# A change to a kernel

A Trainium2 kernel in raw Bass. Each change is traced through the code before it is run; then its result is given, and at the end why.

## The inputs

From the reference program:

~~~python
D_MODEL = 1024
BATCH = 1
SEQ = 512
DEPTH = 2
PLE_DIM = 256
N_EVEN = (DEPTH + 1) // 2
N_ODD = DEPTH // 2
A_WIDTH = D_MODEL // 2
A_GROUPS = 4
A_GROUP_DIM = A_WIDTH // A_GROUPS
A_CHUNK = 128
B_HEADS = 4
B_HEAD_DIM = (D_MODEL // 2) // B_HEADS
B_WIDTH = B_HEADS * B_HEAD_DIM
B_CONV = 4
B_CHUNK = 64
C_HEADS = 8
C_HEAD_DIM = D_MODEL // (2 * C_HEADS)
C_VALUE_DIM = 2 * C_HEAD_DIM
Q_BLOCK = 128
D_FF = 4 * D_MODEL
EVEN_IN = 2 * A_WIDTH + 4 * B_WIDTH + 2 * B_HEADS
NORM_EPS = 1e-6
RES_SCALE = 0.5
CHUNK = 64
CONV_DIM = D_MODEL // 2
CONV_WIDTH = 3
HG_HEADS = 4
HG_DK = 128
HG_DV = (D_MODEL // 2) // HG_HEADS
HG_FDIM = HG_HEADS * HG_DK
HG_WIDTH = HG_HEADS * HG_DV
SB_HEADS = 16
SB_HEAD_DIM = D_MODEL // SB_HEADS
SB_WIDTH = SB_HEADS * SB_HEAD_DIM
D_FF_2 = 4 * D_MODEL
N_EVEN_2 = (DEPTH + 1) // 2
N_ODD_2 = DEPTH // 2
AB_IN = 3 * CONV_DIM + 2 * HG_FDIM + 2 * HG_WIDTH
AB_MIX = CONV_DIM + HG_WIDTH
EPS = 1e-6
_drawn_inputs = setup_inputs
def setup_inputs(seed=0):
    out = dict(first_inputs(seed))
    for name, value in second_inputs(seed + 1).items():
        if name != "x":
            out[name + "_2"] = value
    return out
def setup_inputs(seed=0):
    import zlib
    import numpy as np
    out = dict(_drawn_inputs(seed))
    spreads = {}
    factors = {'gmlp_v_gain': 3.249,
     'attn_q_gain': 2.854,
     'attn_k_gain': 3.046,
     'ln_ple': 4.688,
     'norm_mix_2': 6.713,
     'norm_mlp_2': 46.01,
     'hg_norm_2': 200.0,
     'lb_logits_2': 8.0,
     'q_norm_2': 200.0,
     'k_norm_2': 200.0,
     'w_qkv_2': 8.0,
     'w_out_c_2': 8.0}
    for name, (base, spread) in spreads.items():
        noise = np.random.default_rng([zlib.crc32(name.encode()), seed]).standard_normal(out[name].shape)
        drawn = base * np.exp(spread * noise) if base else spread * noise
        out[name] = __import__('jax').numpy.asarray(drawn.astype(out[name].dtype))
    for name, factor in factors.items():
        out[name] = (out[name] * factor).astype(out[name].dtype)
    return out
~~~

## The kernel

This version passes the check below. Parts that the changes do not touch are left out, as marked.

~~~python
import math
from contextlib import ExitStack
import concourse.bass as bass
from concourse import mybir
F32 = mybir.dt.float32
F32R = mybir.dt.float32r
I32 = mybir.dt.int32
U32 = mybir.dt.uint32
ALU = mybir.AluOpType
ACT = mybir.ActivationFunctionType
AX_X = mybir.AxisListType.X
P = 128
T = 512
NT = T // P
D = 1024
ND = D // P
# ... lines 17 to 24 left out
        self.sem, self.names, self.n = sem, list(names), 0
# ... lines 26 to 30 left out
    def at(self, unit, name):
        return self.sem, unit * len(self.names) + self.names.index(name) + 1
# ... lines 33 to 35 left out
    rows, at = [], 0
# ... lines 37 to 49 left out
def program(nc: bass.Bass, dram, out, upto="end"):
    rows, col, n_tables = vector_rows()
    ctx = ExitStack()
    with ctx:
        def sb(name, shape, dt=F32):
            return ctx.enter_context(nc.sbuf_tensor(name, shape, dt))
        def sem(name):
            return ctx.enter_context(nc.semaphore(name))
# ... lines 58 to 65 left out
        sq = sb("sq", [P, 2, T])
        rb = sb("rb", [P, 2, T])
        tt = sb("tt", [P, 3, T])
        ident = sb("ident", [P, P])
        ones = sb("ones", [P, P])
# ... lines 71 to 86 left out
        ps = [ctx.enter_context(nc.psum_tensor(f"ps{i}", [P, T], F32)) for i in range(2)]
        pair = [ctx.enter_context(nc.psum_tensor(f"pair{i}", [P, 2, T], F32)) for i in range(3)]
# ... lines 89 to 154 left out
        def take(shape):
            n = int(math.prod(shape))
            a = arena[:, arena_at[0]:arena_at[0] + n]
            arena_at[0] += n
            assert arena_at[0] <= scratch_size, arena_at
            if len(shape) == 2:
                a = a.rearrange("p (a b) -> p a b", b=shape[1])
            if len(shape) == 3:
                a = a.rearrange("p (a b c) -> p a b c", b=shape[1], c=shape[2])
            return a
# ... lines 165 to 363 left out
        def setup_scalar(act):
# ... lines 365 to 369 left out
            nc.scalar.activation(neg_exp_a, gates_b[:, 0:4], ACT.Exp).then_inc(acted, 1)
            act.wait_ge(for_act, 1)
            nc.scalar.activation(small[:, 40:42], small[:, 38:40], ACT.Exp).then_inc(acted, 1)
            act.wait_ge(for_act, 2)
            nc.scalar.activation(small[:, 56:68], small[:, 44:56], ACT.Exp).then_inc(acted, 1)
# ... lines 375 to 400 left out
        def ada_product(v, layer, quarter, m):
            part, k = divmod(m, ND)
            acc, w = ada_acc[:, part, :], ada_w[:, m % 4, :]
# ... lines 404 to 412 left out
            if k == ND - 1:
                v.wait_ge(ada_read, 16 * quarter + (4 + 48 * layer + m + 1))
                nc.vector.tensor_copy(small[:, 36:37], ones[:, 0:1]).then_inc(ada_summed, 1)
        def ada_finish(v, layer):
            v.wait_ge(ada_turned, 6 * layer + 8)
            at = 48 * layer
            nc.vector.tensor_tensor(mod[:, at:at + 48], ps[6][:, 0:48], vt[:, col["ada_b_2"] + at:col["ada_b_2"] + at + 48],
                                    ALU.add).then_inc(mod_ready, 1)
# ... lines 421 to 425 left out
        def setup_vector(v):
# ... lines 427 to 436 left out
            nc.vector.tensor_copy(small[:, 33:34], ones[:, 0:1]).then_inc(consts_ready, 1)
# ... lines 438 to 463 left out
            nc.vector.tensor_copy(small[:, 34:35], ones[:, 0:1]).then_inc(for_act, 1)
# ... lines 465 to 469 left out
            nc.vector.tensor_copy(small[:, 35:36], ones[:, 0:1]).then_inc(for_act, 1)
# ... lines 471 to 474 left out
            link(nc.vector.tensor_tensor(small[:, 68:72], small[:, 56:60], small[:, 60:64], ALU.add))
            link(nc.vector.tensor_tensor(small[:, 68:72], small[:, 68:72], small[:, 64:68], ALU.add))
            link(nc.vector.reciprocal(small[:, 72:76], small[:, 68:72]))
            link(nc.vector.tensor_tensor(lb, small[:, 56:60], small[:, 72:76], ALU.mult))
            link(nc.vector.tensor_scalar(one_minus_lb, lb, -1.0, 1.0, ALU.mult, ALU.add))
# ... lines 480 to 485 left out
        norm_pe = Steps(sem("norm_pe"), ["sum"])
        norm_act = Steps(sem("norm_act"), [f"sq{k}" for k in range(ND)] + ["ln", "rstd"])
# ... lines 488 to 494 stand in the diff
        def normed(i):
# ... lines 496 to 509 stand in the diff
        def raw_low(v, i, k):
            if i in RAW_INTO:
                hi, lo = RAW_INTO[i]
                v.wait_ge(raw_hi, ND * (i - 1) + k + 1)
                nc.vector.scalar_tensor_tensor(out=lo[:, k, :], in0=h[:, k, :], scalar=norm_gain(i, k)[0],
                                               in1=hi[:, k, :].bitcast(F32), op0=ALU.mult, op1=ALU.subtract
                                               ).then_inc(raw_lo, 1)
        def norm_add(v, i, k):
# ... lines 518 to 524 stand in the diff
            if k >= 1:
# ... lines 526 to 531 stand in the diff
                              ("ln_mix_o", 0), ("ln_mlp", 8), ("ln_ple", 8)][i]
                c = col[name] + base + k
                return vt[:, c:c + 1], 0.0
            n = i - 6
            s = 24 * n + k
            return mod_gain[:, 8 * n + k:8 * n + k + 1], mod[:, s:s + 1]
# ... lines 538 to 543 stand in the diff
            nc.tensor.matmul(norm_bank(i)[:, :], ones[:, :], sq[:, 0, :], start=False, stop=True).then_inc(*norm_pe("sum"))
        def norm_root(act, i):
            act.wait_ge(*norm_pe.at(i, "sum"))
            nc.scalar.activation(rb[:, 1, :], norm_bank(i)[:, :], ACT.Ln, scale=1.0 / D, bias=eps_col
                                 ).then_inc(*norm_act("ln"))
            act.wait_ge(*norm_act.at(i, "ln"))
            nc.scalar.activation(rs[:, :], rb[:, 1, :], ACT.Exp, scale=-0.5).then_inc(*norm_act("rstd"))
# ... lines 551 to 575 left out
        def norm_vector(v, i):
# ... lines 577 to 579 left out
            v.wait_ge(*norm_act.at(i, "rstd"))
# ... lines 581 to 589 left out
        def add_chunk(v, q, j, n, gate, wide=False):
            v.wait_ge(*done(q, j))
            bank = ps[j] if wide else ps[j % 2]
            nc.vector.scalar_tensor_tensor(out=h[:, n, :], in0=bank[:, :], scalar=gate, in1=h[:, n, :],
                                           op0=ALU.mult, op1=ALU.add).then_inc(bank_free[j], 1)
# ... lines 595 to 602 left out
        def half_part(pe, name, half, n, places, mixed=None):
# ... lines 604 to 656 left out
        mlp_act = Steps(sem("mlp_act"), sum(([f"square{n}", f"hi{n}"] for n in range(8)), []))
# ... lines 658 to 686 left out
        def mlp_scalar(act, i, norm_before, next_norm):
            mid_hi, _ = mlp_tiles(i)[1]
            if norm_before in RAW_INTO:
                norm_root(act, norm_before)
            for u, q, quarter in mlp_quarters(act, i):
# ... lines 692 to 697 left out
                for n in range(8):
# ... lines 699 to 701 left out
                    nc.scalar.activation(tt[:, n % 3, :], relu[:, n % 2, :], ACT.Square).then_inc(*mlp_act(f"square{n}"))
# ... lines 703 to 711 left out
        def mlp_vector(v, i, layer2, norm_before, next_norm):
            mid_hi, mid_lo = mlp_tiles(i)[1]
            if norm_before in RAW_INTO:
                v.wait_ge(*norm_act.at(norm_before, "rstd"))
            if i == 0:
                for slot in range(4):
                    nc.vector.tensor_copy(small[:, 35:36], ones[:, 0:1]).then_inc(ada_read, 1)
                    v.wait_ge(ada_read, slot + 1)
                for slot in range(2):
                    nc.vector.tensor_copy(small[:, 35:36], ones[:, 0:1]).then_inc(ada_turned, 1)
                    v.wait_ge(ada_turned, slot + 1)
            for u, q, quarter in mlp_quarters(v, i):
                def beside(n):
                    if with_ada(i, quarter):
                        for m in ada_pieces_at(n):
                            ada_product(v, i, quarter, m)
# ... lines 728 to 757 left out
        ple_pe = Steps(sem("ple_pe"), ["p0", "p1"] + [f"proj{n}" for n in range(8)])
        ple_act = Steps(sem("ple_act"), ["p0", "p1"])
        ple_dve = Steps(sem("ple_dve"), [f"mul{n}" for n in range(8)] + ["add"])
# ... lines 761 to 763 left out
        def ple_tensor(pe, i, norm_before):
# ... lines 765 to 773 left out
            for n in range(8):
# ... lines 775 to 778 left out
                if n < 2:
                    pe.wait_ge(*ple_act.at(i, "p1"))
# ... lines 781 to 802 left out
        def ple_vector(v, i, norm_before, next_norm):
# ... lines 804 to 810 left out
            v.wait_ge(*norm_act.at(norm_before, "rstd"))
            logits(0)
            for n in range(8):
# ... lines 814 to 822 left out
                nc.vector.tensor_tensor(h[:, n, :], h[:, n, :], tt[:, n % 3, :], ALU.add).then_inc(ple_add, 1)
                if n >= 2:
                    norm_add(v, next_norm, n - 1)
# ... lines 826 to 831 stand in the diff
        def rsqrt(act, steps, unit, name, src, dst, tmp, scale):
            nc.scalar.activation(tmp, src, ACT.Ln, scale=scale, bias=eps_col).then_inc(*steps(f"{name}_ln"))
            act.wait_ge(*steps.at(unit, f"{name}_ln"))
            nc.scalar.activation(dst, tmp, ACT.Exp, scale=-0.5).then_inc(*steps(f"{name}_rs"))
# ... lines 836 to 839 left out
        gmlp_act = Steps(sem("gmlp_act"), ["sq", "v_ln", "v_rs", "nat", "hi"])
# ... lines 841 to 845 left out
        def gmlp_tensor(pe):
# ... lines 847 to 855 left out
            for g in range(4):
                gm_v = gm_vs[:, g % 2, :]
                pe.wait_ge(*freed(*gmlp_chunks(g)[1]))
                nc.tensor.matmul(ps[2][:, :], ones[:, :], gm_v, start=True, stop=True).then_inc(*gmlp_pe("mean"))
                front(g + 1, 0)
                pe.wait_ge(*gmlp_act.at(g, "sq"))
                nc.tensor.matmul(ps[3][:, :], ones[:, :], sq[:, 0, :], start=True, stop=True).then_inc(*gmlp_pe("var"))
# ... lines 863 to 874 left out
        def gmlp_scalar(act):
# ... lines 876 to 884 left out
            for g in range(4):
                act.wait_ge(*gmlp_dve.at(g, "xc"))
                nc.scalar.activation(sq[:, 0, :], gm_xc, ACT.Square).then_inc(*gmlp_act("sq"))
# ... lines 888 to 895 left out
        def gmlp_vector(v):
            for g in range(4):
# ... lines 898 to 900 left out
                nc.vector.scalar_tensor_tensor(out=gm_xc, in0=ps[2][:, :], scalar=-1.0 / P, in1=gm_v, op0=ALU.mult,
                                               op1=ALU.add).then_inc(*gmlp_dve("xc"))
                v.wait_ge(*gmlp_dve.at(g, "xc"))
                v.wait_ge(*gmlp_act.at(g, "v_rs"))
                nc.vector.tensor_tensor(gm_xc, gm_xc, rb[:, 0, :], ALU.mult).then_inc(*gmlp_dve("vn"))
                c = col["gmlp_v_gain"] + g
                v.wait_ge(*gmlp_pe.at(g, "mix"))
                nc.vector.scalar_tensor_tensor(out=blocks(gm_s), in0=blocks(ps[5][:, :]), scalar=vt[:, c:c + 1],
                                               in1=over_blocks(gmlp_bs[:, g, :]), op0=ALU.mult,
                                               op1=ALU.add).then_inc(*gmlp_dve("s"))
# ... lines 911 to 933 left out
        def gates_scalar(act):
# ... lines 935 to 943 left out
            nc.scalar.activation(ga_e, ga_e, ACT.Exp, scale=-1.0).then_inc(*gates_act("exp"))
            act.wait_ge(*gates_act.at(0, "exp"))
            nc.scalar.activation(ga_e, ga_e, ACT.Ln, bias=1.0).then_inc(*gates_act("ln"))
        def gates_first(v):
            v.wait_ge(*gates_pe.at(0, "turn"))
            logits = ps[5][:, 0:32].rearrange("p (b e) -> p b e", e=8)
            nc.vector.tensor_tensor(ga_x, logits[:, :, 4:8], gates_b[:, 4:8].unsqueeze(1).to_broadcast([P, NT, 4]),
                                    ALU.add).then_inc(*gates_dve("x"))
            nc.vector.tensor_copy(small[:, 37:38], ones[:, 0:1]).then_inc(*gates_dve("copy"))
        def gates_rest(v):
            v.wait_ge(*gates_act.at(0, "ln"))
            nc.vector.scalar_tensor_tensor(out=ga_x, in0=ga_x, scalar=0.0, in1=ga_e, op0=ALU.max,
                                           op1=ALU.add).then_inc(*gates_dve("sp"))
# ... lines 957 to 973 left out
        decay = dl_cols[:, 36:40]
# ... lines 975 to 986 left out
        delta_act = Steps(sem("delta_act"), ["kb", "kd", "vb"]
                          + sum(([f"y{l - 1}"] * (l > 1) + [f"p{l}"] for l in range(1, LEVELS)), []) + ["z", "y6", "w", "u"])
        delta_dve = Steps(sem("delta_dve"), ["decay", "x_i", "y_i", "at", "am1", "pt", "x", "y", "q_dec"]
# ... lines 990 to 1000 left out
        def delta_tensor(pe):
# ... lines 1002 to 1010 left out
            def k_sum(u):
# ... lines 1012 to 1014 left out
                nc.tensor.matmul(ps[6][:, :], ones[:, :], sq[:, 1, :], start=True, stop=True).then_inc(*dfront_pe("k_sum"))
            def q_sum(u):
# ... lines 1017 to 1019 left out
                nc.tensor.matmul(ps[7][:, :], ones[:, :], sq[:, 0, :], start=True, stop=True).then_inc(*dfront_pe("q_sum"))
            def o_sum(u):
                pe.wait_ge(*delta_out_act.at(u, "o_sq"))
                nc.tensor.matmul(ps[3][:, :], ones[:, :], dl_w, start=True, stop=True).then_inc(delta_o_sum, 1)
# ... lines 1024 to 1031 left out
            for u in range(4):
                def beside(place):
                    first, n = BESIDE.get(place, (0, 0))
                    for d in range(first, first + n, 2):
                        if u < 3:
                            dense(pe, quads["delta"] + u + 1, d // 8, x_hi, x_lo, ks=range(d % 8, d % 8 + 2))
                        else:
                            half_part(pe, "out_e", 0, d // 4, range(d % 4, d % 4 + 2), lambda k: gmlp_dve.at(k, "lo"))
# ... lines 1040 to 1060 left out
                beside("s0")
# ... lines 1062 to 1065 left out
                beside("s1")
                pe.wait_ge(*delta_act.at(u, "vb"))
                for l in range(1, LEVELS):
                    n = 2 ** l
                    pe.wait_ge(*delta_dve.at(u, f"am{l}"))
                    pe.wait_ge(*delta_dve.at(u, "x" if l == 1 else f"xm{l - 1}"))
# ... lines 1072 to 1080 stand in the diff
                    halved(4, dl_y, lambda b: packed(dl_p[:, b * 64:(b + 1) * 64], n), n, f"x{l}")
                    beside(f"b{l}")
                pe.wait_ge(*delta_dve.at(u, "xm6"))
                turned(5, dl_x, "turn6")
                beside("w")
# ... lines 1086 to 1105 left out
        def delta_scalar(act):
            def decays_first(u):
                act.wait_ge(*dfront_pe.at(u, "rows_g"))
                nc.scalar.activation(dl_eg, ps[2][:, :], ACT.Exp).then_inc(*dfront_act("eg"))
                act.wait_ge(*dfront_dve.at(u, "gc_col"))
                nc.scalar.activation(egcol, gccol, ACT.Exp).then_inc(*dfront_act("egc"))
            def decays_rest(u):
                act.wait_ge(*dfront_dve.at(u, "dt_arg"))
                nc.scalar.activation(dl_dt, dl_dt, ACT.Exp).then_inc(*dfront_act("dt"))
                act.wait_ge(*dfront_dve.at(u, "kd_arg"))
                nc.scalar.activation(kdcol, kdcol, ACT.Exp).then_inc(*dfront_act("kd_col"))
# ... lines 1117 to 1120 left out
            def squared(u, x):
                buf, c = {"q": (dl_q, 0), "k": (dl_k, 1)}[x]
                act.wait_ge(*dfront_act.at(u, f"{x}_s"))
                nc.scalar.activation(sq[:, c, :], buf, ACT.Square).then_inc(*dfront_act(f"{x}_sq"))
# ... lines 1125 to 1136 left out
            def o_high(u):
                act.wait_ge(*delta_out_dve.at(u, "o_g"))
                nc.scalar.activation(m_hi[:, 4 + u, :], tt[:, 0, :], ACT.Copy).then_inc(*delta_out_act("o_hi"))
# ... lines 1140 to 1150 left out
            for u in range(4):
# ... lines 1152 to 1161 left out
                scaled(dl_kb, ps[6], becol, "kb")
# ... lines 1163 to 1167 left out
                    o_root(u - 1)
                for l in range(1, LEVELS):
# ... lines 1170 to 1182 stand in the diff
                    if l == 6:
                        if u < 3:
# ... lines 1185 to 1202 left out
                nc.scalar.activation(dl_w, dl_o, ACT.Square).then_inc(*delta_out_act("o_sq"))
            o_root(3)
            o_high(3)
        def delta_vector(v):
# ... lines 1207 to 1258 left out
            def k_normal(u):
                v.wait_ge(*dfront_act.at(u, "k_rs"))
                nc.vector.tensor_tensor(dl_k, dl_k, rb[:, 1, :], ALU.mult).then_inc(*dfront_dve("k_n"))
# ... lines 1262 to 1288 left out
            for u in range(4):
# ... lines 1290 to 1295 left out
                nc.vector.tensor_copy(decay, blocks(dl_eg)[:, :, P - 1:P].rearrange("p b o -> p (b o)")
                                      ).then_inc(*delta_dve("decay"))
                nc.vector.tensor_copy(blocks(dl_x), over_blocks(ident[:, :])).then_inc(*delta_dve("x_i"))
                nc.vector.tensor_copy(blocks(dl_y), over_blocks(ident[:, :])).then_inc(*delta_dve("y_i"))
                v.wait_ge(*delta_pe.at(u, "kk"))
                front_own(u, "dtb")
                nc.vector.tensor_tensor(dl_at, ps[4][:, :], dl_dtb, ALU.mult).then_inc(*delta_dve("at"))
# ... lines 1303 to 1321 left out
                for l in range(1, LEVELS):
# ... lines 1323 to 1328 left out
                    nc.vector.tensor_tensor(left(dl_x, n), left(dl_x, n), packed(ps[4][:, 0:T // 2], n), ALU.add
                                            ).then_inc(*delta_dve(f"xm{l}"))
# ... lines 1331 to 1339 stand in the diff
                        if l == 5:
# ... lines 1341 to 1377 left out
        class Front:
            def __init__(self, name, out, q, k, v, nat):
                self.out, self.raw = out, name == "attn"
                self.quad, self.q, self.k, self.v, self.nat = name, q, k, v, nat
                self.q_summed, self.k_summed, self.v_turned = (sem(f"{name}_{x}") for x in ("q_sum", "k_sum", "v_turn"))
                self.q_rooted = Steps(sem(f"{name}_q_root"), ["sq", "q_ln", "q_rs"])
                self.k_rooted = Steps(sem(f"{name}_k_root"), ["sq", "k_ln", "k_rs"])
                self.v_nat, self.q_n, self.k_n = (sem(f"{name}_{x}") for x in ("v_nat", "q_n", "k_n"))
# ... lines 1386 to 1419 left out
            def q_sum(self, pe, w, bank):
                if w >= 8:
                    return
                pe.wait_ge(*self.q_rooted.at(w, "sq"))
# ... lines 1424 to 1427 left out
                nc.tensor.matmul(bank[:, :], ones64[:, :], sq[:, 0, :], start=True, stop=True).then_inc(self.q_summed, 1)
            def k_sum(self, pe, w, bank, bank_read=None):
                if w >= 8:
                    return
                pe.wait_ge(*self.k_rooted.at(w, "sq"))
# ... lines 1433 to 1436 left out
                nc.tensor.matmul(bank[:, :], ones64[:, :], sq[:, 1, :], start=True, stop=True).then_inc(self.k_summed, 1)
# ... lines 1438 to 1458 left out
            def squared(self, act, x, w):
# ... lines 1460 to 1465 left out
                nc.scalar.activation(sq[:, c, :], buf, ACT.Square).then_inc(*root("sq"))
# ... lines 1467 to 1479 left out
            def q_normal(self, v, w, gain):
                v.wait_ge(*self.q_rooted.at(w, "q_rs"))
                nc.vector.scalar_tensor_tensor(out=self.q[w % 2], in0=self.q[w % 2], scalar=gain, in1=rb[:, 0, :],
                                               op0=ALU.mult, op1=ALU.mult).then_inc(self.q_n, 1)
            def k_normal(self, v, w, gain):
                v.wait_ge(*self.k_rooted.at(w, "k_rs"))
                nc.vector.scalar_tensor_tensor(out=self.k[w % 2], in0=self.k[w % 2], scalar=gain, in1=rb[:, 1, :],
                                               op0=ALU.mult, op1=ALU.mult).then_inc(self.k_n, 1)
        N_ITEMS = 8 * NT
        def item(g):
# ... lines 1490 to 1509 stand in the diff
        def at_col(g, what):
            c = 8 * (g % 4) + 2 * ("max", "sum", "inv", "lam").index(what)
            return at_small[:, c:c + 2]
        def at_bank(u):
            return ps[1] if u < 7 else ps[7]
        def attn_constants():
            for c in range(NT):
                last = nc.vector.tensor_scalar(at_bias[:, c * P:(c + 1) * P], idx[:, :], -1.0, float(384 - c * P),
                                               ALU.mult, ALU.add)
            last.then_inc(bias_made, 1)
            nc.vector.wait_ge(bias_made, 1)
            nc.vector.tensor_scalar(at_o, at_bias, 0.0, BIG, ALU.is_lt, ALU.mult).then_inc(bias_made, 1)
            nc.vector.wait_ge(bias_made, 2)
            nc.vector.tensor_tensor(at_bias, at_bias, at_o, ALU.add).then_inc(bias_made, 1)
            nc.vector.wait_ge(bias_made, 3)
            nc.vector.tensor_scalar(at_dist, at_bias, -1.0, None, ALU.mult).then_inc(bias_made, 1)
        def attn_tensor(pe):
            f = at_front
            def scores(g):
                if g >= N_ITEMS:
                    return
                u, i, b, n = item(g)
# ... lines 1532 to 1546 stand in the diff
                pe.wait_ge(f.v_nat, u + 1)
                if u + 2 < 8:
                    pe.wait_ge(*f.q_rooted.at(u + 2, "q_ln"))
                for kb in range(NT):
                    last = nc.tensor.matmul(at_bank(u)[:, kb * P:T], at_nat[:, kb * P:(kb + 1) * P], at_w[:, kb, kb * P:T],
                                            start=(kb == 0), stop=(kb == NT - 1), skip_group_check=True)
                last.then_inc(at_pv, 1)
            def o_sum(u, bank):
                pe.wait_ge(*at_mix.at(u, "o_sq"))
                nc.tensor.matmul(bank[:, :], ones[:, :], at_sq, start=True, stop=True).then_inc(at_o_summed, 1)
# ... lines 1557 to 1565 left out
            for g in range(N_ITEMS):
                u, i, b, n = item(g)
                f.parts(pe, u, i, 0)
# ... lines 1569 to 1575 stand in the diff
                f.parts(pe, u, i, 1)
                if i == 3:
# ... lines 1578 to 1586 left out
        def attn_scalar(act):
            f = at_front
            def exps(g):
                if g >= N_ITEMS:
                    return
# ... lines 1592 to 1598 stand in the diff
                act.wait_ge(at_pv, u + 1)
                nc.scalar.activation(at_o, at_bank(u)[:, :], ACT.Copy).then_inc(*at_mix("o_raw"))
                act.wait_ge(*at_mix.at(u, "o_raw"))
                nc.scalar.activation(at_sq, at_o, ACT.Square).then_inc(*at_mix("o_sq"))
# ... lines 1603 to 1605 left out
            def o_high(u):
                act.wait_ge(at_o_t, u + 1)
                nc.scalar.activation(m_hi[:, u, :], tt[:, 0, :], ACT.Copy).then_inc(at_o_hi, 1)
# ... lines 1609 to 1625 left out
            for g in range(N_ITEMS):
# ... lines 1627 to 1639 left out
                act.wait_ge(at_turn, g + 1)
                nc.scalar.activation(at_w[:, 0:b + 1, b * P:(b + 1) * P],
                                     pair[g % 3][:, 0, 0:n].rearrange("p (k t) -> p k t", t=P), ACT.Copy).then_inc(at_kept, 1)
# ... lines 1643 to 1647 left out
                if (u, i) == (6, 1):
                    f.taken(act, "v", 7, sq[:, 0, :])
# ... lines 1650 to 1652 left out
            o_root(7, ps[6])
            o_high(7)
# ... lines 1655 to 1671 stand in the diff
                                               op1=ALU.mult).then_inc(at_o_t, 1)
            def rest(u):
# ... lines 1674 to 1680 stand in the diff
            full_low(v, 3, 0, at_w)
            f.rooted(v, "q", 0)
# ... lines 1683 to 1692 left out
            full_low(v, 3, 7, at_w)
            maxima(0)
# ... lines 1695 to 1701 stand in the diff
                nc.vector.tensor_scalar(at_col(g, "lam"), at_col(g, "inv"), neg_lam, None, ALU.mult).then_inc(*at_share("lam"))
                nc.vector.tensor_scalar(p0, p0, at_col(g, "inv")[:, 0:1], None, ALU.mult).then_inc(*at_share("p0"))
                v.wait_ge(*at_share.at(g, "p0"))
                nc.vector.scalar_tensor_tensor(out=p0, in0=p1, scalar=at_col(g, "lam")[:, 1:2], in1=p0, op0=ALU.mult,
                                               op1=ALU.add).then_inc(*at_share("diff"))
                for n_out in out_ends(u, i, 0):
                    add_half(v, "out_o", 0, n_out, 1.0)
                if g == 0:
                    f.rooted(v, "k", 1)
# ... lines 1711 to 1717 stand in the diff
                    f.k_normal(v, u + 1, k_gain)
                if i == 2 and u:
# ... lines 1720 to 1725 left out
        st_q, st_k = [take([T]) for _ in range(2)], [take([T]) for _ in range(2)]
        st_v, st_nat = take([T]), take([T])
        st_log = [take([2, T]) for _ in range(3)]
# ... lines 1729 to 1734 left out
        st_item = Steps(sem("st_item"), ["sp", "sum", "lb", "lw"])
# ... lines 1736 to 1738 left out
        def stick_tensor(pe):
            f = st_front
# ... lines 1741 to 1747 stand in the diff
                if g >= 3:
                    pe.wait_ge(st_kept, g - 2)
                for r in range(2):
                    half = slice(64 * r, 64 * r + 64)
                    nc.tensor.matmul(pair[g % 3][:, r, 0:n], st_q[u % 2][half, b * P:(b + 1) * P],
                                     st_k[u % 2][half, 0:n], start=True, stop=False)
                for r in range(2):
                    last = nc.tensor.matmul(pair[g % 3][:, r, n - P:n], ident_r[:, :], barred[:, :], start=False, stop=True)
                last.then_inc(st_z, 1)
            def values(u):
# ... lines 1758 to 1761 left out
                for kb in range(NT):
                    for r in range(2):
                        last = nc.tensor.matmul(pv_bank(u)[64 * r:64 * r + 64, kb * P:T],
                                                st_nat[:, kb * P + 64 * r:kb * P + 64 * r + 64],
                                                st_w[:, r, kb, kb * P:T], start=(kb == 0), stop=(kb == NT - 1),
# ... lines 1767 to 1773 left out
            for g in range(3):
                scores(g)
# ... lines 1776 to 1782 stand in the diff
                    for kb in range(b + 1):
                        last = nc.tensor.transpose(pair[g % 3][:, r, kb * P:(kb + 1) * P],
                                                   st_log[g % 3][:, r, kb * P:(kb + 1) * P], ident[:, :])
# ... lines 1786 to 1796 left out
        def stick_scalar(act):
            f = st_front
# ... lines 1799 to 1805 stand in the diff
                act.wait_ge(*st_soft.at(g, "abs"))
                nc.scalar.activation(buf, buf, ACT.Exp, scale=-1.0).then_inc(*st_soft("exp"))
# ... lines 1808 to 1818 left out
            soft(1)
# ... lines 1820 to 1826 stand in the diff
                if i == 0 and u:
# ... lines 1828 to 1837 left out
                nc.scalar.activation(st_w[:, :, 0:b + 1, b * P:(b + 1) * P],
                                     pair[g % 3][:, :, 0:n].rearrange("p r (k t) -> p r k t", t=P), ACT.Copy
# ... lines 1840 to 1842 left out
                if (u, i) == (6, 1):
                    f.taken(act, "v", 7, sq[:, 0, :])
# ... lines 1845 to 1847 left out
        def stick_vector(v):
# ... lines 1849 to 1853 left out
                                        ).then_inc(st_lo, 1)
# ... lines 1855 to 1861 stand in the diff
                nc.vector.scalar_tensor_tensor(out=sp, in0=z, scalar=0.0, in1=buf, op0=ALU.max, op1=ALU.add
                                               ).then_inc(*st_item("sp"))
                v.wait_ge(*st_item.at(g, "sp"))
                for r in range(2):
                    back = st_sp[:, r, 0:n][:, ::-1]
                    last = nc.vector.tensor_tensor_scan(st_sum[:, r, 0:n][:, ::-1], back, back, 0.0, ALU.add, ALU.max)
                last.then_inc(*st_item("sum"))
                for n_out in out_ends(*divmod(g - 1, NT), 1):
# ... lines 1870 to 1919 left out
        def hgrn_tensor(pe):
# ... lines 1921 to 1936 left out
            def o_sum(u):
                pe.wait_ge(*hout_act.at(u, "o_sq"))
                nc.tensor.matmul(ps[6][:, :], ones[:, :], sq[:, 0, :], start=True, stop=True).then_inc(hout_sum, 1)
# ... lines 1940 to 1962 left out
            for u in range(4):
                def beside(l):
                    first, n = HGRN_BESIDE[l]
                    for d in range(first, first + n, 2):
                        if u < 3:
                            x = "fgqv"[d // 8]
                            read = hout_act.at(u - 1, "o_ln") if u else freed(*hgrn_chunk(0, "f"))
                            whole(hgrn_chunk(u + 1, x), range(d % 8, d % 8 + 2), (ps[6], read) if x == "q" else None)
                        else:
                            half_part(pe, "out_ab", 0, d // 4, range(d % 4, d % 4 + 2), lambda k: conv_dve.at(k, "lo"))
# ... lines 1973 to 2011 left out
        def hgrn_scalar(act):
# ... lines 2013 to 2040 left out
            def decay(u, l):
                steps = hgrn_act if l else hfront_act
                e = hg_es[:, (LEVELS * u + l) % 2, :]
                act.wait_ge(*d_made(u, l))
                nc.scalar.activation(e, e, ACT.Abs).then_inc(*steps(f"abs{l}"))
                act.wait_ge(*steps.at(u, f"abs{l}"))
                nc.scalar.activation(e, e, ACT.Exp, scale=-1.0).then_inc(*steps(f"e{l}"))
# ... lines 2048 to 2050 left out
            def o_high(u):
                act.wait_ge(*hout_dve.at(u, "o_g"))
                nc.scalar.activation(m_hi[:, 4 + u, :], tt[:, 0, :], ACT.Copy).then_inc(*hout_act("o_hi"))
# ... lines 2054 to 2063 left out
            for u in range(4):
                decay(u, 1)
                nc.scalar.activation(hg_eb, hg_bs[:, u % 2, :], ACT.Exp).then_inc(*hgrn_act("eb"))
                decay(u, 2)
                act.wait_ge(*hgrn_dve.at(u, "kd_arg"))
                nc.scalar.activation(hg_kd, hg_kd, ACT.Exp).then_inc(*hgrn_act("kd"))
                if u:
                    o_root(u - 1)
                decay(u, 3)
                act.wait_ge(*hgrn_pe.at(u, "v_turn"))
                nc.scalar.activation(hg_vn, ps[7][:, :], ACT.Copy).then_inc(*hgrn_act("vn"))
# ... lines 2075 to 2083 stand in the diff
                    logs(u + 1)
                decay(u, 6)
                if u < 3:
                    plain(u + 1, "q", hg_qs[:, (u + 1) % 2, :])
                    decay(u + 1, 0)
# ... lines 2089 to 2092 left out
                nc.scalar.activation(sq[:, 0, :], hg_o, ACT.Square).then_inc(*hout_act("o_sq"))
            o_root(3)
            o_high(3)
        def hgrn_vector(v):
# ... lines 2097 to 2119 left out
            def forget(u):
                q, j = hgrn_chunk(u, "f")
                v.wait_ge(*freed(q, j))
                nc.vector.tensor_scalar(hg_f, hg_f, one_minus_lb[:, u:u + 1], lb[:, u:u + 1], ALU.mult, ALU.add
                                        ).then_inc(*hfront_dve("f"))
                v.wait_ge(*hfront_dve.at(u, "f"))
                nc.vector.tensor_scalar(hg_ks[:, u % 2, :], hg_f, -1.0, 1.0, ALU.mult, ALU.add).then_inc(*hfront_dve("k"))
# ... lines 2127 to 2188 left out
            for u in range(4):
# ... lines 2190 to 2215 left out
                    gated(u - 1)
                v.wait_ge(*hgrn_act.at(u, "eb"))
# ... lines 2218 to 2228 stand in the diff
                out_part(5)
                joined(u, 6)
# ... lines 2231 to 2239 left out
                for b in (1, 2):
                    s, last_token = slice(b * P, (b + 1) * P), (b + 1) * P - 1
                    v.wait_ge(*hgrn_dve.at(u, f"s{b - 1}"))
                    nc.vector.scalar_tensor_tensor(out=hg_s[:, b, :], in0=hg_s[:, b - 1, :],
                                                   scalar=hg_eb[:, last_token:last_token + 1], in1=ps[7][:, s],
                                                   op0=ALU.mult, op1=ALU.add).then_inc(*hgrn_dve(f"s{b}"))
# ... lines 2246 to 2254 left out
        def project(name, next_norm, mixed, layer2=None):
            return (lambda e: project_tensor(e, name, mixed), lambda e: project_scalar(e, name, next_norm),
                    lambda e: project_vector(e, name, layer2, next_norm))
        def mlp(i, norm_before, next_norm, layer2=None):
# ... lines 2259 to 2323 left out
        def _(sp):
# ... lines 2325 to 2328 left out
        def _(pool):
# ... lines 2330 to 2332 left out
        def _(pe):
# ... lines 2334 to 2340 left out
        def _(act):
# ... lines 2342 to 2348 left out
        def _(v):
# ... lines 2350 to 2375 left out
~~~

## The check

Each version is built for the chip and then run in the instruction-level simulator with its race detector on. The run must end, and the outputs must be finite and agree with the reference within bounds. A version can fail by a data race, a semaphore race, a deadlock, NaN or inf, wrong values, a read of memory that it has not written, or a refusal by the build. The simulator fills memory that was never written with NaN and refuses most reads of bytes that still belong to an earlier tile.

## Change 1, to the kernel above

~~~diff
--- before.py
+++ after.py
@@ -488,7 +488,7 @@
         norm_dve = Steps(sem("norm_dve"), [f"acc{k}" for k in range(1, ND - 1)])
         full_act = Steps(sem("full_act"), [f"hi{k}" for k in range(ND)])
         full_dve = Steps(sem("full_dve"), ["t0", "t1"] + sum(([f"lo{k}", f"t{k + 2}"] for k in range(6)), []) + ["lo6", "lo7"])
-        raw_hi, raw_lo = sem("raw_hi"), sem("raw_lo")
+        raw_hi, raw_lo, raw_sum = sem("raw_hi"), sem("raw_lo"), sem("raw_sum")
         X, M = (x_hi, x_lo), (m_hi, m_lo)
         RAW_INTO = {1: X, 2: X, 3: M, 4: X, 5: X}
         FULL = [0, 3, 6, 7, 8, 9]
@@ -496,14 +496,14 @@
             if i in RAW_INTO:
                 return lambda k: (raw_lo, ND * (i - 1) + k + 1)
             return lambda k: full_dve.at(FULL.index(i), f"lo{k}")
-        def squares(k):
+        def squares(i, k):
             if k == 0:
                 return rb[:, 1, :]
-            return sq[:, 0, :] if k == ND - 1 else ps[5 + 2 * (k % 2)][:, :]
+            return sq[:, 0, :] if k == ND - 1 and i not in RAW_INTO else ps[5 + 2 * (k % 2)][:, :]
         def norm_square(act, i, k):
             if k >= 2:
                 act.wait_ge(*norm_dve.at(i, f"acc{max(k - 2, 1)}"))
-            nc.scalar.activation(squares(k), h[:, k, :], ACT.Square).then_inc(*norm_act(f"sq{k}"))
+            nc.scalar.activation(squares(i, k), h[:, k, :], ACT.Square).then_inc(*norm_act(f"sq{k}"))
             if i in RAW_INTO:
                 nc.scalar.activation(RAW_INTO[i][0][:, k, :], h[:, k, :], ACT.Identity, scale=norm_gain(i, k)[0]
                                      ).then_inc(raw_hi, 1)
@@ -518,7 +518,12 @@
             v.wait_ge(*norm_act.at(i, f"sq{k}"))
             if k >= 2:
                 v.wait_ge(*norm_dve.at(i, f"acc{k - 1}"))
-            nc.vector.tensor_tensor(rb[:, 1, :], rb[:, 1, :], squares(k), ALU.add).then_inc(*norm_dve(f"acc{k}"))
+            nc.vector.tensor_tensor(rb[:, 1, :], rb[:, 1, :], squares(i, k), ALU.add).then_inc(*norm_dve(f"acc{k}"))
+        def norm_add_last(v, i):
+            if i in RAW_INTO:
+                v.wait_ge(*norm_act.at(i, "sq7"))
+                v.wait_ge(*norm_dve.at(i, "acc6"))
+                nc.vector.tensor_tensor(rb[:, 1, :], rb[:, 1, :], squares(i, ND - 1), ALU.add).then_inc(raw_sum, 1)
         def norm_add_behind(v, i, k):
             if k >= 2:
                 norm_add(v, i, k - 1)
@@ -526,6 +531,7 @@
                 raw_low(v, i, k - 1)
             if k == ND - 1:
                 raw_low(v, i, k)
+                norm_add_last(v, i)
         def norm_gain(i, k):
             if i < 6:
                 name, base = [("ln_mix_e", 0), ("ln_mlp", 0), ("ln_ple", 0),
@@ -538,6 +544,10 @@
         def norm_bank(i):
             return ps[4] if i in (1, 4) else ps[2]
         def norm_tensor(pe, i):
+            if i in RAW_INTO:
+                pe.wait_ge(raw_sum, i)
+                nc.tensor.matmul(norm_bank(i)[:, :], ones[:, :], rb[:, 1, :], start=True, stop=True).then_inc(*norm_pe("sum"))
+                return
             pe.wait_ge(*norm_dve.at(i, "acc6"))
             nc.tensor.matmul(norm_bank(i)[:, :], ones[:, :], rb[:, 1, :], start=True, stop=False)
             pe.wait_ge(*norm_act.at(i, "sq7"))
@@ -826,6 +836,7 @@
                 if n >= 1:
                     raw_low(v, next_norm, n - 1)
             raw_low(v, next_norm, 7)
+            norm_add_last(v, next_norm)
         ple_open = sem("ple_open")
         ple_dve.names.remove("add")
         ple_add = sem("ple_add")
@@ -1072,9 +1083,9 @@
                     if l > 1:
                         turned(5, dl_x, f"turn{l - 1}")
                     halved(7, dl_am, lambda b: left(dl_x[:, b * P:(b + 1) * P], n), n, f"p{l}")
-                    if l == 1 and u < 3:
+                    beside(f"a{l}")
+                    if l == 2 and u < 3:
                         rows(u + 1)
-                    beside(f"a{l}")
                     pe.wait_ge(*delta_act.at(u, f"p{l}"))
                     if l == 1:
                         pe.wait_ge(*delta_dve.at(u, "y"))
@@ -1170,13 +1181,12 @@
                     if l > 1:
                         taken(dl_y, 5, f"y{l - 1}")
                     taken(dl_p, 7, f"p{l}", T // 2)
-                    if l == 1 and u < 3:
+                    if l == 2 and u < 3:
                         decays_first(u + 1)
-                    if l == 3:
-                        if u < 3:
-                            decays_rest(u + 1)
-                        if u:
-                            o_high(u - 1)
+                    if l == 3 and u:
+                        o_high(u - 1)
+                    if l == 4 and u < 3:
+                        decays_rest(u + 1)
                     if l == 5 and u < 3:
                         silu(u + 1, "q")
                         silu(u + 1, "k")
@@ -1331,9 +1341,8 @@
                     if u < 3:
                         if l == 1:
                             conv(u + 1, 0)
-                        if l == 2:
+                        if l == 3:
                             decays(u + 1)
-                        if l == 3:
                             conv(u + 1, 1)
                         if l == 4:
                             conv(u + 1, 2, range(2))
@@ -1490,20 +1499,21 @@
             u, i = divmod(g, NT)
             b = NT - 1 - i
             return u, i, b, (b + 1) * P
+        def rising(g):
+            u, b = divmod(g, NT)
+            return u, b, b, (b + 1) * P
         arena_at[0] = 0
         at_q, at_k = [take([T]) for _ in range(2)], [take([T]) for _ in range(2)]
         at_v, at_nat = take([T]), take([T])
-        at_pr = [take([2, T]) for _ in range(2)]
+        at_pr = [take([2, T]) for _ in range(3)]
         at_w = take([NT, T])
         at_bias, at_o, at_sq, at_rb, at_ln = take([T]), take([T]), take([T]), take([T]), take([T])
-        at_dist = sb("at_dist", [P, T], F32R)[:, :]
-        at_eyes = sb("at_eyes", [P, 2, P], F32R)
-        at_eye = [at_eyes[:, i, :] for i in range(2)]
+        at_dist = sb("at_dist", [P, T])[:, :]
         at_small = take([4 * 8])
         bias_made = sem("bias_made")
         at_front = Front("attn", "out_o", at_q, at_k, at_v, at_nat)
         at_z, at_turn, at_pv, at_o_summed = sem("at_z"), sem("at_turn"), sem("at_pv"), sem("at_o_sum")
-        at_max, at_exp, at_kept, at_eyed = sem("at_max"), sem("at_exp"), sem("at_kept"), sem("at_eyed")
+        at_max, at_exp, at_kept, at_sloped = sem("at_max"), sem("at_exp"), sem("at_kept"), sem("at_sloped")
         at_share = Steps(sem("at_share"), ["inv", "lam", "p0", "diff"])
         at_mix = Steps(sem("at_mix"), ["o_raw", "o_sq", "o_ln", "o_rs"])
         at_o_t, at_o_hi, at_o_lo = sem("at_o_t"), sem("at_o_hi"), sem("at_o_lo")
@@ -1532,15 +1542,12 @@
                 if i == 0:
                     pe.wait_ge(f.q_n, u + 1)
                     pe.wait_ge(f.k_n, u + 1)
-                    pe.wait_ge(at_eyed, u + 1)
                 if g >= 3:
                     pe.wait_ge(at_kept, g - 2)
                 for r in range(2):
                     half = slice(64 * r, 64 * r + 64)
-                    nc.tensor.matmul(pair[g % 3][:, r, 0:n], at_q[u % 2][half, b * P:(b + 1) * P],
-                                     at_k[u % 2][half, 0:n], start=True, stop=False)
-                for r in range(2):
-                    last = nc.tensor.matmul(pair[g % 3][:, r, 0:n], at_eye[u % 2], at_dist[:, T - n:T], start=False, stop=True)
+                    last = nc.tensor.matmul(pair[g % 3][:, r, 0:n], at_q[u % 2][half, b * P:(b + 1) * P],
+                                            at_k[u % 2][half, 0:n], start=True, stop=True)
                 last.then_inc(at_z, 1)
             def values(u):
                 pe.wait_ge(at_kept, NT * u + NT)
@@ -1569,7 +1576,7 @@
                 pe.wait_ge(*at_share.at(g, "diff"))
                 for kb in range(b + 1):
                     last = nc.tensor.transpose(pair[g % 3][:, 0, kb * P:(kb + 1) * P],
-                                               at_pr[g % 2][:, 0, kb * P:(kb + 1) * P], ident[:, :])
+                                               at_pr[g % 3][:, 0, kb * P:(kb + 1) * P], ident[:, :])
                 last.then_inc(at_turn, 1)
                 if i == 0 and u:
                     o_sum(u - 1, ps[1])
@@ -1592,7 +1599,7 @@
                 u, i, b, n = item(g)
                 act.wait_ge(at_max, g + 1)
                 for r in range(2):
-                    nc.scalar.activation(at_pr[g % 2][:, r, 0:n], pair[g % 3][:, r, 0:n], ACT.Exp,
+                    nc.scalar.activation(at_pr[g % 3][:, r, 0:n], at_pr[g % 3][:, r, 0:n], ACT.Exp,
                                          bias=at_col(g, "max")[:, r:r + 1], accum_out=at_col(g, "sum")[:, r:r + 1]
                                          ).then_inc(at_exp, 1)
             def raw(u):
@@ -1655,17 +1662,21 @@
         def attn_vector(v):
             f = at_front
             k_gain = vt[:, col["attn_k_gain"]:col["attn_k_gain"] + 1]
-            def eye(u):
-                if u == 0:
-                    v.wait_ge(bias_made, 4)
-                nc.vector.tensor_scalar(at_eye[u % 2], ident[:, :], 0.5 ** (u + 1), None, ALU.mult).then_inc(at_eyed, 1)
             def maxima(g):
                 if g >= N_ITEMS:
                     return
                 u, i, b, n = item(g)
                 v.wait_ge(at_z, g + 1)
-                nc.vector.tensor_reduce(at_col(g, "max"), pair[g % 3][:, :, 0:n], AX_X, ALU.max, negate=True
-                                        ).then_inc(at_max, 1)
+                if g == 0:
+                    v.wait_ge(bias_made, 4)
+                if g >= 3:
+                    v.wait_ge(at_turn, g - 2)
+                sloped = at_pr[g % 3][:, :, 0:n]
+                nc.vector.scalar_tensor_tensor(out=sloped, in0=at_dist[:, T - n:T].unsqueeze(1).to_broadcast([P, 2, n]),
+                                               scalar=0.5 ** (u + 1), in1=pair[g % 3][:, :, 0:n], op0=ALU.mult,
+                                               op1=ALU.add).then_inc(at_sloped, 1)
+                v.wait_ge(at_sloped, g + 1)
+                nc.vector.tensor_reduce(at_col(g, "max"), sloped, AX_X, ALU.max, negate=True).then_inc(at_max, 1)
             def turned_o(u):
                 v.wait_ge(*at_mix.at(u, "o_rs"))
                 nc.vector.scalar_tensor_tensor(out=tt[:, 0, :], in0=at_o, scalar=sub_gain, in1=at_rb, op0=ALU.mult,
@@ -1674,7 +1685,6 @@
                 v.wait_ge(at_o_hi, u + 1)
                 nc.vector.tensor_tensor(m_lo[:, u, :], tt[:, 0, :], m_hi[:, u, :].bitcast(F32), ALU.subtract
                                         ).then_inc(at_o_lo, 1)
-            eye(0)
             v.wait_ge(*norm_act.at(3, "rstd"))
             full(v, 3, 0, at_w)
             full(v, 3, 1, at_w)
@@ -1695,7 +1705,7 @@
             maxima(1)
             for g in range(N_ITEMS):
                 u, i, b, n = item(g)
-                p0, p1 = at_pr[g % 2][:, 0, 0:n], at_pr[g % 2][:, 1, 0:n]
+                p0, p1 = at_pr[g % 3][:, 0, 0:n], at_pr[g % 3][:, 1, 0:n]
                 v.wait_ge(at_exp, 2 * g + 2)
                 nc.vector.reciprocal(at_col(g, "inv"), at_col(g, "sum")).then_inc(*at_share("inv"))
                 v.wait_ge(*at_share.at(g, "inv"))
@@ -1711,7 +1721,6 @@
                 maxima(g + 2)
                 if i == 0 and u < 7:
                     f.q_normal(v, u + 1, q_gain_o)
-                    eye(u + 1)
                 if i == 1 and u:
                     turned_o(u - 1)
                 if i == 1 and u < 7:
@@ -1741,7 +1750,7 @@
             def scores(g):
                 if g >= N_ITEMS:
                     return
-                u, i, b, n = item(g)
+                u, i, b, n = rising(g)
                 if i == 0:
                     pe.wait_ge(f.q_n, u + 1)
                     pe.wait_ge(f.k_n, u + 1)
@@ -1776,7 +1785,7 @@
             f.part(pe, "k", 1, range(0, 8))
             f.q_sum(pe, 1, ps[1])
             for g in range(N_ITEMS):
-                u, i, b, n = item(g)
+                u, i, b, n = rising(g)
                 f.parts(pe, u, i, 0)
                 pe.wait_ge(st_weight, g + 1)
                 for r in range(2):
@@ -1799,7 +1808,7 @@
             def soft(g):
                 if g >= N_ITEMS:
                     return
-                u, i, b, n = item(g)
+                u, i, b, n = rising(g)
                 buf = st_log[g % 3][:, :, 0:n]
                 act.wait_ge(st_z, g + 1)
                 nc.scalar.activation(buf, pair[g % 3][:, :, 0:n], ACT.Abs).then_inc(*st_soft("abs"))
@@ -1820,7 +1829,7 @@
             f.squared(act, "k", 1)
             f.q_root(act, 1, ps[1])
             for g in range(N_ITEMS):
-                u, i, b, n = item(g)
+                u, i, b, n = rising(g)
                 buf = st_log[g % 3][:, :, 0:n]
                 act.wait_ge(*st_item.at(g, "lw"))
                 nc.scalar.activation(buf, buf, ACT.Exp).then_inc(st_weight, 1)
@@ -1855,7 +1864,7 @@
             f.q_normal(v, 0, q_gain_s)
             f.k_normal(v, 0, k_gain)
             for g in range(N_ITEMS):
-                u, i, b, n = item(g)
+                u, i, b, n = rising(g)
                 z, buf = pair[g % 3][:, :, 0:n], st_log[g % 3][:, :, 0:n]
                 sp, total = st_sp[:, :, 0:n], st_sum[:, :, 0:n]
                 v.wait_ge(*st_soft.at(g, "ln"))
@@ -2075,9 +2084,9 @@
                 decay(u, 4)
                 act.wait_ge(*hgrn_pe.at(u, "k_turn"))
                 nc.scalar.activation(hg_kn, ps[5][:, :], ACT.Copy).then_inc(*hgrn_act("kn"))
+                decay(u, 5)
                 if u < 3:
                     gates(u + 1)
-                decay(u, 5)
                 if u:
                     o_high(u - 1)
                 if u < 3:
@@ -2218,11 +2227,10 @@
                 nc.vector.tensor_tensor(hg_qd, hg_qs[:, u % 2, :], hg_eb, ALU.mult).then_inc(*hgrn_dve("qd"))
                 take_level(u, 3)
                 out_part(3)
-                if u < 3:
-                    forget(u + 1)
                 joined(u, 5)
                 to_boundary(u, 6)
                 if u < 3:
+                    forget(u + 1)
                     gate(u + 1)
                 take_level(u, 4)
                 out_part(4)
~~~

### Trace

1. Hunks in order.
- Norms: new semaphore `raw_sum`; for i in `RAW_INTO` (1 to 5) the last square goes to ps[7] instead of `sq[:, 0, :]`. `norm_add_last` adds it to `rb[:, 1, :]`, and `norm_tensor` sums with one matmul. `ple_vector` and `norm_add_behind` call it.
- Delta: PE `rows(u + 1)` moves from l=1 to l=2, behind `beside`; ACT `decays_first` 1→2 and `decays_rest` 3→4; DVE `decays` 2→3.
- Attention: `at_pr` goes from two to three slots, `at_eyes`/`at_eyed` go away, `at_dist` becomes F32, and `maxima` adds the slope term into `at_pr`.
- Stick: six uses of `item(g)` become `rising(g)`.
- HGRN: ACT `gates(u + 1)` goes behind `decay(u, 5)`; DVE `forget(u + 1)` goes behind `to_boundary(u, 6)`.

2. Is `raw_sum` counted right? PE does `pe.wait_ge(raw_sum, i)`. Norms 1, 2, 3, 4, 5 each increment once, provided each takes exactly one caller. `ple_vector` issues `norm_add` for k=1..6 directly (n=2..7, k=n-1), then `norm_add_last`, without `norm_add_behind`. For a next norm outside `RAW_INTO` the call does nothing. In `norm_add_behind` the call sits under `if k == ND - 1`, so once per norm. At norm 3 the count becomes 3, matching the wait.

3. Does the k=7 square collide in ps[7]? `squares(i, 7)` is `ps[5 + 2 * 1]`, also used by k=1, 3, 5. ACT waits `acc{max(5, 1)}` = acc5 first, and acc5 is the DVE read of the k=5 square. DVE then waits `sq7` and `acc6` before adding into `rb`. PE reads `rb` only at `raw_sum` >= i, and `norm_root` overwrites `rb[:, 1, :]` only after `sum`. That chain is ordered.

4. Who writes ps[7] next? The DVE read of ps[7] now comes behind `raw_low(v, i, 7)`, so a PE that starts raw products on `raw_lo` could reach ps[7] before the add. The Trainium skill makes two engines in one bank and quadrant an error. Printed users of ps[7] inside phases, such as `q_sum`, HGRN `s` and attention's u=7 bank, come behind ACT or DVE results of that phase. The first banks of `mlp_tensor`, `ple_tensor` and `half_part` are left out. `add_chunk` uses `ps[j % 2]` unless wide. No printed line shows an early write; this remains a residual risk.

5. Is the matmul complete? `start=True, stop=True` over `rb[:, 1, :]`, F32, one bank of 512 columns. The sum holds k=0 in `rb`, acc1 to acc6, and k=7: eight squares. The separate `sq` matmul is skipped by `return`; its `sq7` wait moves into `norm_add_last`.

6. Delta ordering, u=0. PE at l=2: p2, `beside("a2")`, `rows(1)`, then the wait on ACT `p2`. ACT at l=2: y1, p2, `decays_first(1)`, which waits `rows_g`. ACT's p2 copy precedes its block and PE reaches `rows` without needing more from ACT on the printed lines, so no cycle there. `decays_first` also waits `gc_col`. Could that come from DVE `decays` at l=3, behind xm3? xm3 needs PE x3, which needs ACT p3, behind `decays_first`: that would be a cycle. The same argument one level lower would have stopped the passing version (l=1 wait, `decays` at l=2 behind xm2, needing p2). So `gc_col` is not made there; its line is left out.

7. `decays_rest` at ACT l=4 waits `dt_arg` and `kd_arg`, made by DVE `decays`, now at l=3. DVE at the end of l=3 has xm3, which needs only ACT p3; ACT has passed p3 before l=4. `conv(u + 1, 1)` follows in the same slot. The offset between producer and consumer is one level, and no wait points forward.

8. Attention space. Arena: 1024 (q) + 1024 (k) + 1024 (v, nat) + 3072 + 2048 + 2560 + 32 = 10784 floats, growth 1024. `scratch_size` is not printed. The printed stick `take` calls give 2048 + 1024 + 3072 = 6144, and `st_w`, indexed with [2, 4, 512], is 4096 more if it is there too, besides `st_sp` and `st_sum` at up to 2048: 12288. That makes the arena plausibly large enough.

9. Slope arithmetic. Before, `0.5 ** (u + 1)` times the identity multiplied `at_dist[:, T - n:T]` into both r halves. Now `op0=mult` by the same scalar and `op1=add` of the scores gives the same sum, with `at_dist` broadcast over r. Item 0: n=512, slice 0:512; item 3: n=128, slice 384:512. One PSUM input, one SBUF input, SBUF output: legal on VectorE, which takes at most one tensor from PSUM.

10. First read of `at_dist`: `maxima(0)` waits `bias_made` 4, the increment of the instruction writing it. Later items follow on DVE. The removed `at_eyed` wait guarded operands PE no longer reads. `q_n` and `k_n` waits remain.

11. Slot reuse in `at_pr`. `maxima(3)` writes slot 0 and waits `at_turn` >= 1: transposes of item 0 are done, and those followed its `diff`, the last DVE read of p0 and p1. `maxima(31)` waits 29, item 28, same slot. Item 0 to 2 need no guard. The reduction waits `at_sloped` g+1, ACT waits `at_max` g+1 and exponentiates in place; the two r halves are disjoint.

12. Can the new wait stall? In loop g, `maxima(g + 2)` waits `at_z` g+3; PE's scores there waited `at_kept` g, which followed `at_turn` g. The new demand `at_turn` >= g is already implied. PSUM: `pair[g % 3]` is read by DVE in `maxima(g)`, then overwritten by transposes only behind `diff` of g. Closed.

13. Stick with `rising`: g=0 gives b=0, n=128; g=3 gives b=3, n=512; g=4 returns to b=0. All three engines' loops plus `scores` and `soft` switch, so PE, ACT and DVE agree on n. The bar is on `n - P:n`, the diagonal block in either order. Every unit still writes `st_w[:, :, 0:b+1, b*P:(b+1)*P]` for b=0..3 before `values` reads `st_w[:, r, kb, kb * P:T]`. Slots are g % 3, width independent, with each buffer written 0:n before being read 0:n.

14. HGRN, u=0: ACT runs `kn`, `decay(0, 5)`, `gates(1)`, `logs(1)`, `decay(0, 6)`. DVE runs `joined(0, 5)`, `to_boundary(0, 6)`, `forget(1)`, `gate(1)`. If `joined` waits for e5, ACT now supplies it before `gates`; `forget` waits on `gates`, which needs nothing from later DVE work on the printed lines. `forget` still precedes `gate(1)`. The bodies of `gates`, `joined` and `to_boundary` are left out.

15. Weighing: no certain fault was met. The riskiest new access is the DVE write into `at_pr[g % 3]`, closed by `v.wait_ge(at_turn, g - 2)` and `v.wait_ge(at_sloped, g + 1)`. What remains open is ps[7] held longer by the raw norms (a data race if PE starts there early), and `gc_col`'s unseen place (a hang). The forecast is a pass.

Verdict before the run: it passes the check (chance of passing: 71 in 100).

### Result

The version passed the check. It also gave the right result on a Trainium2 chip.

## Why change 1 passed

A near version deadlocked:

~~~text
DeadlockException: Deadlock detected!
simulate(): machine quiescent with 64 timeline(s) still parked — deadlock:
  core 0 I-1211: parked on SemWait { wait: SyncWait { sync_type: semaphore, id: 106, ant_name: Some("mm_done"), wait_mode: sem_ge_reg, wait_value: None, wait_reg: Some("Pool_tmp_1207") }, receive_overhead_ns: 8 }
  core 0 I-13442: parked on SemWait { wait: SyncWait { sync_type: semaphore, id: 136, ant_name: Some("norm_pe"), wait_mode: sem_ge_imm, wait_value: Some(4), wait_reg: None }, receive_overhead_ns: 8 }
[cut]
~~~

From that version to this one:

~~~diff
--- before.py
+++ after.py
@@ -520,4 +520,9 @@
                 v.wait_ge(*norm_dve.at(i, f"acc{k - 1}"))
             nc.vector.tensor_tensor(rb[:, 1, :], rb[:, 1, :], squares(i, k), ALU.add).then_inc(*norm_dve(f"acc{k}"))
+        def norm_add_last(v, i):
+            if i in RAW_INTO:
+                v.wait_ge(*norm_act.at(i, "sq7"))
+                v.wait_ge(*norm_dve.at(i, "acc6"))
+                nc.vector.tensor_tensor(rb[:, 1, :], rb[:, 1, :], squares(i, ND - 1), ALU.add).then_inc(raw_sum, 1)
         def norm_add_behind(v, i, k):
             if k >= 2:
@@ -525,9 +530,7 @@
             if k >= 1:
                 raw_low(v, i, k - 1)
-            if k == ND - 1 and i in RAW_INTO:
+            if k == ND - 1:
                 raw_low(v, i, k)
-                v.wait_ge(*norm_act.at(i, "sq7"))
-                v.wait_ge(*norm_dve.at(i, "acc6"))
-                nc.vector.tensor_tensor(rb[:, 1, :], rb[:, 1, :], squares(i, k), ALU.add).then_inc(raw_sum, 1)
+                norm_add_last(v, i)
         def norm_gain(i, k):
             if i < 6:
@@ -834,4 +837,5 @@
                     raw_low(v, next_norm, n - 1)
             raw_low(v, next_norm, 7)
+            norm_add_last(v, next_norm)
         ple_open = sem("ple_open")
         ple_dve.names.remove("add")
~~~

The place most easily broken is the new count `raw_sum`. `norm_tensor` now waits `pe.wait_ge(raw_sum, i)` for norms 1 to 5 before the one matmul that increments `norm_pe`, so every path that leads into such a norm must give exactly one increment.

There are two printed paths. `norm_add_behind` ends with `norm_add_last(v, i)` at `k == ND - 1`. `ple_vector` calls `norm_add` itself for k=1 to 6, so it needs its own `norm_add_last(v, next_norm)`, and has it.

The near version kept the last addition inside `norm_add_behind` alone. Its message shows a wait on `norm_pe` for 4. `Steps.at` with the one name "sum" gives unit + 1, so the unit is norm 3, the wait in `norm_root`. That norm is likely fed by `ple_vector`: `raw_sum` stayed at 2, PE waited for 3, and ACT waited behind PE. The Pool wait on `mm_done` is likely downstream. The rule, from the code, is that a counted wait needs every earlier increment.

The increment also carries the data order: `acc6` and `sq7` precede the add in `rb[:, 1, :]`, and PE reads only after it. ps[7] is rewritten for k=7 only after `acc5`, its last read.

The trace in hindsight. Step 2 decided it: it saw that `ple_vector` goes round `norm_add_behind` and makes its own call, which is what the near version lacked. Step 3 closed the ps[7] reuse.

Step 1 is false in "six uses of `item(g)`": five become `rising(g)` (`scores`, `soft` and three loops), as step 13 lists. Step 7 is false in "needs only ACT p3": `dl_y`, taken by ACT as y2, feeds that product too; y2 precedes p3 on ACT.

Steps 4, 6, 8 and 14 rested on left-out lines. The pass settles the ps[7] race and the `gc_col` cycle for this run; the chip's right result is its own evidence. Step 15 named `at_pr` as riskiest, where the near run points to `raw_sum`.

To carry over. When a wait moves to a new semaphore that counts units, list every routine that feeds such a unit, those that bypass the shared helper included, and check that each increments it once.
